# A change to a kernel

A Trainium2 kernel in Tile. Each change is traced through the code before it is run; then its result is given, and at the end why.

## The inputs

From the reference program:

~~~python
D_MODEL = 1024
BATCH = 1
SEQ = 2048
DEPTH = 1
N_MIXERS = 4
D_FF = 4 * D_MODEL
RMS_EPS = 1e-6
CONV_KERNEL = 31
SHORT_CONV = 3
FOX_HEADS = 16
FOX_HEAD_DIM = D_MODEL // FOX_HEADS
Q_BLOCK = 128
GLA_HEADS = 4
GLA_DK = D_MODEL // 2
GLA_DV = D_MODEL
GLA_DK_HEAD = GLA_DK // GLA_HEADS
GLA_DV_HEAD = GLA_DV // GLA_HEADS
GLA_GATE_RANK = 16
GLA_TAU = 16.0
GLA_CHUNK = 64
kernel_name = "interleaved_conv_fox_gla_hybrid"
_drawn_inputs = setup_inputs
def setup_inputs(seed: int = 0) -> dict:
    key = jax.random.key(seed)
    ks = iter(jax.random.split(key, 40))
    f32 = jnp.float32
    def nrm(shape, scale):
        return jax.random.normal(next(ks), shape, f32) * scale
    def gain(shape):
        return 1.0 + nrm(shape, 0.05)
    nA, nB, nC, nD = (_layers_of(m) for m in range(N_MIXERS))
    D = D_MODEL
    return {
        "x": nrm((BATCH, SEQ, D), 1.0),
        "mix_norm": gain((DEPTH, D)),
        "mlp_norm": gain((DEPTH, D)),
        "mlp_w1": nrm((DEPTH, D, D_FF), D ** -0.5),
        "mlp_w2": nrm((DEPTH, D_FF, D), D_FF ** -0.5),
        "a_w_in": nrm((nA, D, 2 * D), D ** -0.5),
        "a_b_in": nrm((nA, 2 * D), 0.02),
        "a_conv_w": nrm((nA, CONV_KERNEL, D), CONV_KERNEL ** -0.5),
        "a_conv_b": nrm((nA, D), 0.02),
        "a_ln_g": gain((nA, D)),
        "a_ln_b": nrm((nA, D), 0.02),
        "a_w_out": nrm((nA, D, D), D ** -0.5),
        "a_b_out": nrm((nA, D), 0.02),
        "b_w_in": nrm((nB, D, 3 * D), D ** -0.5),
        "b_conv_w": nrm((nB, SHORT_CONV, D), SHORT_CONV ** -0.5),
        "b_w_out": nrm((nB, D, D), D ** -0.5),
        "c_w_qkv": nrm((nC, D, 3 * D), D ** -0.5),
        "c_q_norm": gain((nC, FOX_HEAD_DIM)),
        "c_k_norm": gain((nC, FOX_HEAD_DIM)),
        "c_w_f": nrm((nC, D, FOX_HEADS), 0.1 * D ** -0.5),
        "c_b_f": 2.0 + nrm((nC, FOX_HEADS), 1.0),
        "c_w_out": nrm((nC, D, D), D ** -0.5),
        "d_w_in": nrm((nD, D, 2 * GLA_DK + 2 * GLA_DV), D ** -0.5),
        "d_w_g1": nrm((nD, D, GLA_GATE_RANK), D ** -0.5),
        "d_w_g2": nrm((nD, GLA_GATE_RANK, GLA_DK), GLA_GATE_RANK ** -0.5),
        "d_b_g": nrm((nD, GLA_DK), 0.02),
        "d_o_norm": gain((nD, GLA_DV_HEAD)),
        "d_w_out": nrm((nD, GLA_DV, D), GLA_DV ** -0.5),
    }
def setup_inputs(seed=0):
    import zlib
    import numpy as np
    out = dict(_drawn_inputs(seed))
    spreads = {}
    factors = {'a_b_in': 4.834, 'a_conv_b': 2.802, 'a_ln_b': 5.095, 'a_b_out': 3.09}
    for name, (base, spread) in spreads.items():
        noise = np.random.default_rng([zlib.crc32(name.encode()), seed]).standard_normal(out[name].shape)
        drawn = base * np.exp(spread * noise) if base else spread * noise
        out[name] = __import__('jax').numpy.asarray(drawn.astype(out[name].dtype))
    for name, factor in factors.items():
        out[name] = (out[name] * factor).astype(out[name].dtype)
    return out
~~~

## The kernel

This version passes the check below.

~~~python
from contextlib import ExitStack
import numpy as np
import concourse.bass as bass
import concourse.tile as tile
from concourse import mybir
from concourse._compat import with_exitstack
from concourse.masks import make_identity
F32 = mybir.dt.float32
F32R = mybir.dt.float32r
AF = mybir.ActivationFunctionType
ALU = mybir.AluOpType
PSUM = bass.MemoryType.PSUM
P = 128
D = 1024
S = 2048
F = 4096
TAPS = 31
HALO = TAPS - 1
EPS = 1e-6
T = 512
NB = S // T
KD = D // P
NF = F // P
G = 4
NG = NF // G
WAIT, GAP, LATE = 7, 9, 2
EARLY = 12
N_LD = {"in": 4, "out": 2}
START = ((8, 6), (18, 6))
HT = HALO + T
V_MIX, V_BIN, V_CB, V_LG, V_LB, V_BO, V_MLP = 0, 8, 24, 32, 40, 48, 56
NV = 64
@with_exitstack
def conformer_mlp(ctx: ExitStack, tc, xT, w_in, w_out, w1, w2, vecs, conv_w, outT):
    nc = tc.nc
    pool = lambda name, **k: ctx.enter_context(tc.tile_pool(name=name, **k))
    const = pool("const", bufs=1)
    dram = pool("dram", bufs=1, space=bass.MemoryType.DRAM)
    psl = pool("psl", bufs=1, space=PSUM)
    front = ctx.enter_context(ExitStack())
    acts = sb = front.enter_context(tc.tile_pool(name="sb", bufs=1))
    n_act, n_tmp = 2 * KD, 4
    psp = front.enter_context(tc.tile_pool(name="psp", bufs=5, space=PSUM))
    psc = front.enter_context(tc.tile_pool(name="psc", bufs=2, space=PSUM))
    vec = const.tile([P, NV], F32, name="vec")
    nc.sync.dma_start(vec, vecs)
    cw = const.tile([P, KD, TAPS], F32, name="cw")
    nc.sync.dma_start(cw, conv_w)
    ident = const.tile([P, P], F32, name="ident")
    make_identity(nc, ident)
    nc.vector.tensor_scalar_mul(ident, ident, float(D))
    inv = const.tile([P, P], F32, name="inv")
    nc.vector.memset(inv, 1.0 / D)
    inv_r = const.tile([P, P], F32R, name="inv_r")
    nc.scalar.copy(inv_r, inv)
    mhalf = const.tile([P, NB], F32, name="mhalf")
    nc.gpsimd.memset(mhalf, -0.5)
    def v(col):
        return vec[:, col : col + 1]
    def halves(hl, src, eng):
        nc.scalar.copy(hl[:, 0, :], src)
        eng.tensor_sub(hl[:, 1, :], src, hl[:, 0, :].bitcast(F32))
    def act_tile():
        return acts.tile([P, 2, T], F32R, name="act", tag="act", bufs=n_act)
    def hid_tile():
        return sb.tile([P, 2, T], F32R, name="hid", tag="hid", bufs=2 * G)
    def act_split(src, eng=nc.vector):
        hl = act_tile()
        halves(hl, src, eng)
        return hl
    def hid_split(src, eng=nc.vector):
        hl = hid_tile()
        halves(hl, src, eng)
        return hl
    def raw_w():
        return sb.tile([P, KD * P], F32, name="raw", tag="raw", bufs=2)
    def w_tile():
        return sb.tile([P, 2, KD * P], F32R, name="w", tag="w", bufs=3)
    def load_w2(g, m, eng=nc.vector):
        raw, hl = raw_w(), w_tile()
        nc.sync.dma_start(raw.rearrange("p (s c) -> p s c", s=4), w2[g // 2, m // 4][:, :, g % 2, m // 2 % 2, :])
        halves(hl, raw, eng)
        def w(x, k, a):
            at = (2 * x + k % 2) * 2 * P + k // 2 * P
            return hl[:, a, at : at + P]
        return w
    def load_w(src, eng=nc.vector):
        raw, hl = raw_w(), w_tile()
        nc.sync.dma_start(raw, src)
        halves(hl, raw, eng)
        return lambda k, a: hl[:, a, k * P : (k + 1) * P]
    tasks = []
    def poll():
        for t in list(tasks):
            t[1] -= 1
            while t[1] <= 0:
                n = next(t[0], None)
                if n is None:
                    tasks.remove(t)
                    break
                t[1] = n
    def spawn(gen):
        tasks.append([gen, 1])
        return tasks[-1]
    def finish(t):
        for _ in t[0]:
            pass
        if t in tasks:
            tasks.remove(t)
    def mm(ps, w, xs):
        for k, x in enumerate(xs):
            for i, (a, b) in enumerate(((0, 0), (0, 1), (1, 0))):
                nc.tensor.matmul(
                    ps,
                    lhsT=w(k, a),
                    rhs=x[:, b, :],
                    start=k == 0 and i == 0,
                    stop=k == len(xs) - 1 and i == 2,
                )
            poll()
    def bank():
        return psp.tile([P, T], F32, name="ps", tag="ps")
    def halo_tile():
        return sb.tile([P, HT], F32, name="h", tag="h", bufs=2 * KD)
    def tmp(name, ln=False):
        return sb.tile([P, T], F32, name=name, tag="lt" if ln else "t", bufs=3 if ln else n_tmp)
    def stream(name, src, n=T, tag="st"):
        t = sb.tile([P, HT], F32, name=name, tag=tag, bufs=3)
        nc.sync.dma_start(t[:, :n], src)
        return t[:, :n]
    def x_tile(k, b):
        return stream("xt", xT[k * P : (k + 1) * P, b * T : (b + 1) * T])
    def stat_buf(ln, name, dtype):
        tag, bufs = ("lstat", 3) if ln else ("stat", 4)
        return sb.tile([P, T], dtype, name=name, tag=tag, bufs=bufs)
    class Stats:
        def __init__(self, ln, eng=nc.gpsimd):
            self.ln, self.eng, self.acc = ln, eng, None
        def bank(self):
            return psl.tile([P, T], F32, name="lps", tag="lps")
        def buf(self, name, dtype=F32):
            return stat_buf(self.ln, name, dtype)
        def add(self, k, t, eng=None):
            eng = eng or self.eng
            if k == 0:
                self.acc = t
            elif k == 1:
                out = self.buf("acc")
                eng.tensor_add(out, self.acc, t)
                self.acc = out
            else:
                eng.tensor_add(self.acc, self.acc, t)
        def add_square(self, k, t, eng=None):
            q = tmp("sq", self.ln)
            nc.scalar.activation(q, t, AF.Square)
            self.add(k, q, eng)
        def mean(self):
            with tc.high_priority():
                pm = self.bank()
                nc.tensor.matmul(pm, lhsT=inv, rhs=self.acc, start=True, stop=True)
                out = self.buf("mean")
                nc.scalar.copy(out, pm)
            return out
        def token_rstd(self):
            pv = self.bank()
            for t in range(T // P):
                nc.tensor.matmul(
                    pv[:, t : t + 1],
                    lhsT=self.acc[:, t * P : (t + 1) * P],
                    rhs=inv[:, 0:1],
                    start=True,
                    stop=True,
                )
            with tc.high_priority():
                var = sb.tile([P, T // P], F32, name="var", tag="var", bufs=2)
                nc.vector.tensor_scalar_add(var, pv[:, : T // P], EPS)
                r = sb.tile([P, T // P], F32, name="r", tag="r", bufs=2)
                nc.gpsimd.tensor_tensor(r, var, mhalf, op=ALU.pow)
                rr = sb.tile([P, 2, T // P], F32R, name="rr", tag="rr", bufs=2)
                nc.vector.tensor_copy(rr[:, 0, :], r)
                nc.vector.tensor_sub(rr[:, 1, :], r, rr[:, 0, :].bitcast(F32))
                dg = []
                for i in range(2):
                    dg.append(self.buf("dg", F32R))
                    for t in range(T // P):
                        half = rr[:, i, t : t + 1].bitcast(F32)
                        nc.vector.tensor_scalar_mul(dg[i][:, t * P : (t + 1) * P], ident, half)
            return dg
        def spread(self, dg):
            pr = self.bank()
            for i in range(2):
                nc.tensor.matmul(pr, lhsT=inv_r, rhs=dg[i], start=i == 0, stop=i == 1)
            with tc.high_priority():
                out = self.buf("rstd")
                nc.scalar.copy(out, pr)
            return out
        def rstd(self):
            with tc.high_priority():
                return self.spread(self.token_rstd())
        def rstd_later(self, wait, gap):
            yield wait
            dg = self.token_rstd()
            yield gap
            return self.spread(dg)
    def x_kept(k, b):
        t = halo_tile()[:, :T]
        nc.sync.dma_start(t, xT[k * P : (k + 1) * P, b * T : (b + 1) * T])
        return t
    def scaled(k, x):
        hl = act_tile()
        nc.scalar.mul(hl[:, 0, :], x, v(V_MIX + k))
        nc.vector.scalar_tensor_tensor(
            hl[:, 1, :], x, v(V_MIX + k), hl[:, 0, :].bitcast(F32), ALU.mult, ALU.subtract
        )
        return hl
    def normed(k, x, rs, sp):
        xn = tmp("xn")
        nc.vector.scalar_tensor_tensor(xn, x, v(V_MIX + k), rs, ALU.mult, ALU.mult)
        return sp(xn)
    tails = [const.tile([P, HALO], F32, name=f"tail{j}") for j in range(KD)]
    spill = [[dram.tile([P, HALO + T], F32, name=f"spill{j}_{i}") for i in range(2)] for j in range(KD)]
    conv_out = [[dram.tile([P, T], F32, name=f"conv{j}_{i}") for i in range(2)] for j in range(KD)]
    def glu_weights(j, eng=nc.gpsimd):
        return [load_w(w_in[c], eng) for c in (j, KD + j)]
    def glu_weights_early(j, eng):
        out = []
        for c in (j, KD + j):
            raw = raw_w()
            nc.sync.dma_start(raw, w_in[c])
            hl = [hid_split(raw[:, h * T : (h + 1) * T], eng) for h in range(2)]
            out.append(lambda k, a, hl=hl: hl[k // 4][:, a, k % 4 * P : (k % 4 + 1) * P])
        return out
    def glu_mm(w, xs):
        pa, pg = bank(), bank()
        mm(pa, w[0], xs)
        mm(pg, w[1], xs)
        return pa, pg
    def glu(j, b, pa, pg, rs=None):
        sg = tmp("sg")
        if rs is None:
            nc.scalar.activation(sg, pg, AF.Sigmoid, bias=v(V_BIN + KD + j))
        else:
            nc.vector.tensor_mul(sg, pg, rs)
            nc.scalar.activation(sg, sg, AF.Sigmoid, bias=v(V_BIN + KD + j))
            ar = tmp("ar")
            nc.vector.tensor_mul(ar, pa, rs)
            pa = ar
        keep = b < 2
        h = halo_tile() if keep else sb.tile([P, HT], F32, name="hs", tag="st", bufs=3)
        nc.vector.scalar_tensor_tensor(h[:, HALO : HALO + T], pa, v(V_BIN + j), sg, ALU.add, ALU.mult)
        if b == 0:
            nc.gpsimd.memset(h[:, :HALO], 0.0)
        else:
            nc.scalar.copy(h[:, :HALO], tails[j])
        if b < NB - 1:
            nc.scalar.copy(tails[j], h[:, T : T + HALO])
        if not keep:
            nc.sync.dma_start(spill[j][b - 2], h[:, : HALO + T])
        return h
    def conv(j, h):
        acc = psc.tile([P, T], F32, name="cacc", tag="cacc")
        nc.vector.tensor_scalar(acc, h[:, 0:T], cw[:, j, 0:1], v(V_CB + j), ALU.mult, ALU.add)
        for k in range(1, TAPS):
            out = acc if k < TAPS - 1 else h[:, HALO : HALO + T]
            nc.vector.scalar_tensor_tensor(out, h[:, k : k + T], cw[:, j, k : k + 1], acc, ALU.mult, ALU.add)
        return h[:, HALO : HALO + T]
    def normalised(j, xc, rs):
        y = tmp("y", True)
        nc.vector.tensor_mul(y, xc, rs)
        s = tmp("s", True)
        nc.scalar.activation(s, y, AF.Silu, scale=v(V_LG + j), bias=v(V_LB + j))
        return s
    def conv_kept(hs):
        st = Stats(True)
        for j in range(KD):
            st.add(j, conv(j, hs[j]))
        return st
    def ln_kept(hs, st):
        mu = st.mean()
        for j in range(KD):
            xc = hs[j][:, HALO : HALO + T]
            nc.vector.tensor_sub(xc, xc, mu)
            st.add_square(j, xc, nc.vector)
        rs = st.rstd()
        return [act_split(normalised(j, hs[j][:, HALO : HALO + T], rs)) for j in range(KD)]
    def ln_spilled(i):
        st = Stats(True)
        for j in range(KD):
            c = conv(j, stream("hc", spill[j][i], HT, "hc"))
            st.add(j, c)
            nc.sync.dma_start(conv_out[j][i], c)
        mu = st.mean()
        for j in range(KD):
            c = stream("c", conv_out[j][i], tag="hc")
            nc.vector.tensor_sub(c, c, mu)
            st.add_square(j, c, nc.vector)
            nc.sync.dma_start(conv_out[j][i], c)
        rs = st.rstd()
        for j in range(KD):
            s = normalised(j, stream("xc", conv_out[j][i], tag="hc"), rs)
            nc.sync.dma_start(conv_out[j][i], s)
    def project(b, ss, eng=nc.vector):
        x2, xs = [], []
        st = Stats(False)
        for m in range(KD):
            w = load_w(w_out[m], eng)
            ps = bank()
            mm(ps, w, ss)
            o = halo_tile()[:, :T]
            nc.vector.scalar_tensor_tensor(o, ps, v(V_BO + m), x_tile(m, b), ALU.add, ALU.add)
            x2.append(o)
            st.add_square(m, o)
        def norm():
            rs = yield from st.rstd_later(WAIT, GAP)
            for m in range(KD):
                xn = tmp("xn2")
                nc.vector.scalar_tensor_tensor(xn, x2[m], v(V_MLP + m), rs, ALU.mult, ALU.mult)
                xs.append(act_split(xn))
                yield 1
        return x2, xs, spawn(norm())
    def mlp_up(g, xs, eng=nc.vector):
        hid = [[] for _ in xs]
        for j in range(G):
            w = load_w(w1[g * G + j], eng)
            for i, x in enumerate(xs):
                ps = bank()
                mm(ps, w, x)
                r = tmp("relu")
                nc.scalar.activation(r, ps, AF.Relu)
                s = tmp("s2")
                nc.scalar.activation(s, r, AF.Square)
                hid[i].append(hid_split(s))
        return hid
    def mlp_down(g, blocks, hid, x2, eng=nc.vector):
        for m in range(KD):
            if m % 2 == 0:
                w = load_w2(g, m, eng)
            for i, b in enumerate(blocks):
                ps = bank()
                mm(ps, lambda k, a: w(m % 2, k, a), hid[i])
                nc.vector.tensor_add(x2[i][m], x2[i][m], ps)
                if g == NG - 1:
                    nc.gpsimd.dma_start(outT[m * P : (m + 1) * P, b * T : (b + 1) * T], x2[i][m])
    def mlp(g, blocks, x2, xs, eng=nc.vector):
        mlp_down(g, blocks, mlp_up(g, xs, eng), x2, eng)
    xs, hs = {b: [] for b in range(NB)}, {0: [], 1: []}
    raws, first = [raw_w(), raw_w()], [w_tile(), w_tile()]
    x0 = []
    for k in range(KD):
        x0.append(x_kept(k, 0))
        if k % 4 == 0:
            for i in range(2):
                part = slice(k * P, (k + 4) * P)
                nc.sync.dma_start(raws[i][:, part], w_in[i * KD][:, part])
                halves(first[i][:, :, part], raws[i][:, part], nc.vector)
        xs[0].append(scaled(k, x0[k]))
    ws = [[lambda k, a, hl=hl: hl[:, a, k * P : (k + 1) * P] for hl in first]]
    def start(b, x, out):
        st = Stats(False, nc.vector)
        for k in range(KD):
            st.add_square(k, x[k])
        rs = yield from st.rstd_later(*START[b])
        out.append(rs)
        if b:
            for k in range(KD):
                xs[b].append(normed(k, x[k], rs, act_split))
                yield 1
    rs0 = []
    t0 = spawn(start(0, x0, rs0))
    poll()
    ws.append(glu_weights_early(1, nc.vector))
    x1 = [x_kept(k, 1) for k in range(KD)]
    pss = [glu_mm(ws[0], xs[0])]
    t1 = spawn(start(1, x1, []))
    ws.append(glu_weights_early(2, nc.gpsimd))
    pss.append(glu_mm(ws[1], xs[0]))
    finish(t0)
    hs[0] += [glu(j, 0, *pss[j], rs0[0]) for j in range(2)]
    hs[0].append(glu(2, 0, *glu_mm(ws[2], xs[0]), rs0[0]))
    finish(t1)
    hs[1] += [glu(j, 1, *glu_mm(ws[j], xs[1])) for j in range(3)]
    def late(b, sp):
        st = Stats(False)
        for k in range(KD):
            st.add_square(k, x_tile(k, b))
            yield LATE
        rs = yield from st.rstd_later(WAIT, GAP)
        for k in range(KD):
            xs[b].append(normed(k, x_tile(k, b), rs, lambda t: sp(t, nc.gpsimd)))
            yield LATE
    t2 = spawn(late(2, hid_split))
    for j in range(3, KD):
        w = glu_weights(j)
        hs[0].append(glu(j, 0, *glu_mm(w, xs[0]), rs0[0]))
        if j == 6:
            finish(t2)
            t3 = spawn(late(3, act_split))
        hs[1].append(glu(j, 1, *glu_mm(w, xs[1])))
    finish(t3)
    def glu_late(j):
        w = glu_weights(j)
        for b in (2, 3):
            glu(j, b, *glu_mm(w, xs[b]))
    for j in range(KD - 1):
        glu_late(j)
    ss = ln_kept(hs[0], conv_kept(hs[0]))
    a2, a, t = project(0, ss, nc.gpsimd)
    glu_late(KD - 1)
    finish(t)
    for g in range(4):
        mlp(g, [0], [a2], [a], nc.gpsimd)
    hid = mlp_up(4, [a], nc.gpsimd)
    ss = ln_kept(hs[1], conv_kept(hs[1]))
    b2, b, t = project(1, ss, nc.gpsimd)
    mlp_down(4, [0], hid, [a2], nc.gpsimd)
    finish(t)
    for g in range(5):
        mlp(g, [1], [b2], [b], nc.gpsimd if g == 0 else nc.vector)
    for g in range(5, NG):
        mlp(g, [0, 1], [a2, b2], [a, b])
    for i in range(2):
        ln_spilled(i)
    front.close()
    def reopened(name, stack, **k):
        return stack.enter_context(tc.tile_pool(name=name, bufs=1, reuse_waits="tile", **k))
    psp = reopened("psb", ctx, space=PSUM)
    low, wts, high, mid, top, sb = [reopened(n, ctx) for n in ("low", "wts", "high", "mid", "top", "sb2")]
    taken = [0]
    def act_pair(name="act"):
        n = taken[0] % 14
        taken[0] += 1
        side, pool_, bufs = ("high", high, 6) if n < 6 else ("low", low, 8)
        return pool_.tile([P, 2, 2, T], F32R, name=name, tag=side, bufs=bufs)
    class Split:
        def __init__(self):
            self.pairs = []
        def add(self, src):
            k = len(self.parts())
            if k % 2 == 0:
                self.pairs.append([act_pair(), 0])
            self.pairs[-1][1] += 1
            halves(self.parts()[k], src, nc.vector)
        def add_pair(self, src):
            t = act_pair()
            self.pairs.append([t, 2])
            nc.scalar.copy(t[:, 0], src)
            nc.vector.tensor_sub(t[:, 1], src, t[:, 0].bitcast(F32))
        def parts(self):
            return [t[:, :, i, :] for t, n in self.pairs for i in range(n)]
    def mid_tile(name):
        return mid.tile([P, T], F32, name=name, tag="m", bufs=3)
    def tmp(name, ln=False):
        return mid_tile(name)
    def pair(name):
        return sb.tile([P, 2, T], F32, name=name, tag="pair", bufs=4)
    def stat_buf(ln, name, dtype):
        return sb.tile([P, 2, T], dtype, name=name, tag="pair", bufs=4)[:, 0, :]
    def pair_tile(name):
        return pair(name)[:, 0, :]
    def xbank():
        return psp.tile([P, T], F32, name="px", tag="ps", bufs=3)
    def ybank():
        return psp.tile([P, T], F32, name="py", tag="py", bufs=2)
    def zbank():
        return psp.tile([P, T], F32, name="pz", tag="pz", bufs=2)
    def w_split(src, eng=nc.vector):
        n = src.shape[-1]
        tag, bufs = ("wq", 2) if n == 2 * T else ("wh", 4)
        hl = wts.tile([P, 2, n], F32R, name="w", tag=tag, bufs=bufs)
        nc.scalar.copy(hl[:, 0, :n], src)
        eng.tensor_sub(hl[:, 1, :n], src, hl[:, 0, :n].bitcast(F32))
        return hl
    def raw_wq(src):
        t = top.tile([P, 2 * T], F32, name="rawq", tag="rawq", bufs=4)
        nc.sync.dma_start(t if src.shape == t.shape else t.rearrange("p (k q c) -> p k q c", k=2, q=2), src)
        return t
    def sum_tile(name):
        return mid.tile([P, 2 * T], F32, name=name, tag="s", bufs=2)
    def wide(name, tag="out"):
        return wts.tile([P, 2, T], F32, name=name, tag=tag, bufs=N_LD[tag])
    def loaded(src, name="ld"):
        t = wide(name, "in")
        if len(src.shape) == 2:
            t = t[:, 0, :]
        nc.sync.dma_start(t, src)
        return t
    def product(ps, hl, xs, offs, first=True):
        n = len(xs)
        for k, (off, x) in enumerate(zip(offs, xs)):
            for i, (a, b) in enumerate(((0, 0), (0, 1), (1, 0))):
                nc.tensor.matmul(
                    ps,
                    lhsT=hl[:, a, off : off + P],
                    rhs=x[:, b, :],
                    start=first and k == 0 and i == 0,
                    stop=k == n - 1 and i == 2,
                    skip_group_check=True,
                )
            poll()
    x2_pairs = [[dram.tile([P, 2, T], F32, name=f"x2_{b}_{m}") for m in range(KD // 2)] for b in range(2)]
    def x2d(b, m):
        return x2_pairs[b][m // 4 * 2 + m % 2][:, m // 2 % 2, :]
    def load_plain(src):
        raw = raw_wq(src)
        hl = w_split(raw)
        return lambda k, a: hl[:, a, k * P : (k + 1) * P]
    def project_spilled(b, ss, norm, w0=None):
        st = Stats(False)
        for m in range(KD):
            w = w0 if w0 and m == 0 else load_plain(w_out[m])
            ps = xbank()
            mm(ps, w, ss)
            xt = loaded(xT[m * P : (m + 1) * P, (b + 2) * T : (b + 3) * T], "xt")
            o = wide("x2")[:, 0, :]
            nc.vector.scalar_tensor_tensor(o, ps, v(V_BO + m), xt, ALU.add, ALU.add)
            nc.sync.dma_start(x2d(b, m), o)
            st.add_square(m, o)
        return spawn(norm(st))
    def x_normed(b, m, rs, xn):
        x = loaded(x2d(b, m), "x2")
        nc.vector.scalar_tensor_tensor(xn, x, v(V_MLP + m), rs, ALU.mult, ALU.mult)
        return xn
    HK = KD // 2
    form = {n: Split() for n in ("B11", "B21", "B22", "T1", "T2", "T3", "T4")}
    n0 = [None] * HK
    def norm_first(st):
        rs = yield from st.rstd_later(WAIT, GAP)
        for k in range(HK):
            if k == 0:
                first = act_pair("n0").bitcast(F32)
                n0[:2] = first[:, 0], first[:, 1]
            elif k > 1:
                n0[k] = sum_tile("n0").rearrange("p (y c) -> p y c", y=2)
            for y in range(2):
                form["B11" if y == 0 else "B21"].add(x_normed(0, y * HK + k, rs, n0[k][:, y, :]))
                yield 1
    def norm_second(st):
        rs = yield from st.rstd_later(WAIT, GAP)
        for k in range(HK):
            b11, b21 = n0[k][:, 0, :], n0[k][:, 1, :]
            b12 = x_normed(1, k, rs, mid_tile("n1"))
            t1, t2 = mid_tile("t1"), mid_tile("t2")
            nc.vector.tensor_sub(t1, b12, b11)
            b22 = x_normed(1, HK + k, rs, b11)
            nc.vector.tensor_sub(t2, b22, t1)
            form["T2"].add(t2)
            form["T1"].add(t1)
            yield 4
            nc.vector.tensor_sub(b12, b22, b12)
            form["T3"].add(b12)
            nc.vector.tensor_sub(b21, b21, t2)
            yield 4
        for k in range(HK):
            form["B22"].add(n0[k][:, 0, :])
            form["T4"].add(n0[k][:, 1, :])
            yield 4
    def second_input(i):
        ss = Split()
        for j in range(KD):
            ss.add(loaded(conv_out[j][i], "s"))
        return ss.parts()
    with tc.high_priority():
        w0 = load_plain(w_out[0])
        ss = second_input(0)
    ta = project_spilled(0, ss, norm_first, w0)
    tb = project_spilled(1, second_input(1), norm_second)
    finish(ta)
    NQ = NF // 2
    HIDDEN = ("B11", "B21", "B22", "B12")
    hid_d = [dram.tile([P, 4, 4, T], F32, name=f"hid_{g}") for g in range(NQ // 4)]
    IN_ORDER = [k * P for k in range(HK)]
    def added(ps, t, out):
        nc.vector.tensor_add(out, ps, t)
        return out
    def squared_relu(c, src=None):
        nc.scalar.activation(c, c if src is None else src, AF.Relu)
        nc.scalar.activation(c, c, AF.Square)
        return c
    class Quad:
        def __init__(self, q):
            self.q, self.early = q, False
        def keep(self, n, t):
            i = HIDDEN.index(n)
            nc.gpsimd.dma_start(hid_d[self.q // 4][:, self.q % 4, i : i + t.shape[1], :], t)
        def product(self, ps, half, n, first=True):
            w, off = half
            product(ps, w, form[n].parts(), [off + k for k in IN_ORDER], first)
        def high(self):
            self.a1 = raw_wq(w1[2 * self.q])
            self.x = xbank()
        def split_high(self):
            w = w_split(self.a1)
            self.w11, self.w12 = (w, 0), (w, T)
        def sums(self):
            a2 = raw_wq(w1[2 * self.q + 1])
            a11, a12, a21, a22 = self.a1[:, :T], self.a1[:, T:], a2[:, :T], a2[:, T:]
            self.s = sum_tile("s")
            s2, s1 = self.s[:, :T], self.s[:, T:]
            nc.vector.tensor_add(s1, a21, a22)
            nc.vector.tensor_sub(s2, s1, a11)
            nc.vector.tensor_sub(a21, a11, a21)
            self.s4, self.a2, self.s2 = a12, a2, s2
        def split_sums(self):
            w = w_split(self.s)
            self.ws2, self.ws1 = (w, 0), (w, T)
        def split_low(self):
            self.ws3 = w_split(self.a2[:, :T]), 0
        def split_last(self):
            nc.vector.tensor_sub(self.s4, self.s4, self.s2)
            self.ws4 = w_split(self.s4), 0
            self.w22 = w_split(self.a2[:, T:]), 0
        def p1(self):
            self.product(self.x, self.w11, "B11")
            self.c1 = pair_tile("p1")
            nc.scalar.copy(self.c1, self.x)
        def p2(self):
            y = ybank()
            self.product(y, self.w12, "B21")
            self.ca = wide("ca", "in")
            squared_relu(added(y, self.c1, self.ca[:, 0, :]))
        def leave(self):
            self.early = dram.tile([P, T], F32, name=f"p1_{self.q}")
            nc.gpsimd.dma_start(self.early, self.c1)
            self.keep("B11", self.ca[:, :1, :])
        def resume(self):
            self.high()
            self.ca = wide("ca", "in")
            self.c1 = self.ca[:, 1, :]
            nc.sync.dma_start(self.c1, self.early)
        def copied(self, ps, name):
            t = pair_tile(name)
            if self.early:
                return added(ps, self.c1, t)
            nc.scalar.copy(t, ps)
            return t
        def p6(self):
            self.product(self.x, self.ws2, "T2", first=bool(self.early))
            self.u2 = self.copied(self.x, "u2")
        def p5(self):
            self.z = zbank()
            self.product(self.z, self.ws1, "T1")
            self.c5 = self.copied(self.z, "p5")
        def p7(self):
            self.product(self.x, self.ws3, "T3", first=False)
            self.cb = wide("cb")
            squared_relu(added(self.x, self.c5, self.cb[:, 0, :]))
        def p3(self):
            self.product(self.z, self.ws4, "B22", first=False)
            squared_relu(added(self.z, self.u2, self.cb[:, 1, :]))
            self.keep("B22", self.cb)
        def p4(self):
            self.product(self.x, self.w22, "T4", first=False)
            c21 = self.ca[:, 1, :]
            if self.early:
                squared_relu(added(self.x, self.c1, c21))
            else:
                squared_relu(c21, self.x)
            if self.early:
                self.keep("B21", self.ca[:, 1:, :])
            else:
                self.keep("B11", self.ca)
    quads = [Quad(q) for q in range(NQ)]
    for u in quads[:EARLY]:
        u.high()
        u.split_high()
        u.p1()
        u.p2()
        u.leave()
    finish(tb)
    last = None
    for u in quads:
        if u.early:
            u.resume()
            u.sums()
        else:
            u.high()
            u.split_high()
            u.sums()
            u.p1()
        if last:
            last.p3()
        u.split_sums()
        if not u.early:
            u.p2()
        u.split_low()
        u.p6()
        u.split_last()
        if last:
            last.p4()
        u.p5()
        u.p7()
        last = u
    last.p3()
    last.p4()
    def hidden(g):
        out = {n: Split() for n in form}
        raws = []
        for k in range(0, 4, 2):
            raw = {}
            for n in HIDDEN:
                if n in ("B11", "B12"):
                    raw[n] = wide("ld", "in")
                else:
                    raw[n] = wts.tile([P, 2, T], F32, name="ld", tag="wh", bufs=4)
                nc.sync.dma_start(raw[n], hid_d[g][:, k : k + 2, HIDDEN.index(n), :])
            raws.append(raw)
        for r in raws:
            out["B11"].add_pair(r["B11"])
        for r in raws:
            out["B21"].add_pair(r["B21"])
            nc.vector.tensor_sub(r["B11"], r["B12"], r["B11"])
        for r in raws:
            nc.vector.tensor_sub(r["B12"], r["B22"], r["B12"])
            t2 = wide("t2")
            nc.vector.tensor_sub(t2, r["B22"], r["B11"])
            out["T2"].add_pair(t2)
            nc.vector.tensor_sub(r["B21"], r["B21"], t2)
        for n, t in (("T1", "B11"), ("T3", "B12"), ("B22", "B22"), ("T4", "B21")):
            for r in raws:
                out[n].add_pair(r[t])
        return {n: t.parts() for n, t in out.items()}
    def blocks(g, o):
        a11, a12, a21, a22 = [raw_wq(w2[g, o][:, i]) for i in range(4)]
        s1, s2 = sum_tile("s1"), sum_tile("s2")
        yield w_split(a11)
        yield w_split(a12)
        nc.vector.tensor_add(s1, a21, a22)
        nc.vector.tensor_sub(s2, s1, a11)
        yield w_split(s2)
        nc.vector.tensor_sub(a21, a11, a21)
        yield w_split(s1)
        nc.vector.tensor_sub(a12, a12, s2)
        yield w_split(a21)
        yield w_split(a12)
        yield w_split(a22)
    def both(tiles, hs, w, first=True):
        for i, ps in enumerate(tiles):
            product(ps, w, hs, [k // 2 * T + i * 2 * P + k % 2 * P for k in range(4)], first)
    steps = NG // 2
    h = hidden(0)
    for g in range(steps):
        end = g == steps - 1
        for o in range(2):
            def base(x, n):
                t = wide("x2")
                nc.sync.dma_start(t, x2_pairs[n][2 * o + x])
                return t
            def kept(ts, name, x, n):
                t = pair(name)
                x2 = base(x, n) if end else None
                for i, ps in enumerate(ts):
                    if end:
                        nc.vector.tensor_add(t[:, i, :], ps, x2[:, i, :])
                    else:
                        nc.scalar.copy(t[:, i, :], ps)
                return t
            def out(x, n, t, ts=()):
                for i, ps in enumerate(ts):
                    nc.vector.tensor_add(t[:, i, :], ps, t[:, i, :])
                if not end:
                    nc.gpsimd.dma_start(x2_pairs[n][2 * o + x], t, accum_op=ALU.add)
                    return
                for i in range(2):
                    m = 4 * o + 2 * i + x
                    nc.sync.dma_start(outT[m * P : (m + 1) * P, (n + 2) * T : (n + 3) * T], t[:, i, :])
            ws = blocks(g, o)
            px, py, pz = [[f() for _ in range(2)] for f in (xbank, ybank, zbank)]
            w = [next(ws) for _ in range(3)]
            both(px, h["B11"], w[0])
            p1 = kept(px, "p1", 0, 0)
            w.append(next(ws))
            both(py, h["B21"], w[1])
            out(0, 0, p1, py)
            w.append(next(ws))
            both(px, h["T2"], w[2], first=False)
            u2 = kept(px, "u2", 0, 1)
            w.append(next(ws))
            both(pz, h["T1"], w[3])
            p5 = kept(pz, "p5", 1, 1)
            w.append(next(ws))
            both(px, h["T3"], w[4], first=False)
            out(1, 1, p5, px)
            both(pz, h["B22"], w[5], first=False)
            out(0, 1, u2, pz)
            both(px, h["T4"], w[6], first=False)
            out(1, 0, kept(px, "c", 1, 0))
            if o == 0 and not end:
                nxt = hidden(g + 1)
        h = nxt
def _tiles(w, group, side=1):
    k, m = w.shape
    t = w.reshape(k // (group * P), group, P, m // (side * P), side, P).transpose(0, 3, 2, 4, 1, 5)
    return np.ascontiguousarray(t.reshape(k // (group * P), m // (side * P), P, side * group * P))
def _cols(a):
    return a.reshape(-1, P).T
def kernel(**inputs):
    import concourse.bacc as bacc
    from concourse.bass_utils import run_bass_kernel_spmd
    a = {k: np.asarray(v) for k, v in inputs.items()}
    arrays = {
        "xT": np.ascontiguousarray(a["x"][0].T),
        "w_in": _tiles(a["a_w_in"][0], KD)[0],
        "w_out": _tiles(a["a_w_out"][0], KD)[0],
        "w1": _tiles(a["mlp_w1"][0], KD)[0],
        "w2": np.ascontiguousarray(
            a["mlp_w2"][0].reshape(NG // 2, 2, 2, 2, P, 2, 2, 2, P).transpose(0, 5, 4, 7, 3, 1, 6, 2, 8)
        ).reshape(NG // 2, 2, P, 4, 2, 2, 2 * P),
        "vecs": np.ascontiguousarray(
            np.concatenate(
                [
                    _cols(a[n][0])
                    for n in ("mix_norm", "a_b_in", "a_conv_b", "a_ln_g", "a_ln_b", "a_b_out", "mlp_norm")
                ],
                axis=1,
            )
        ),
        "conv_w": np.ascontiguousarray(a["a_conv_w"][0].reshape(TAPS, KD, P).transpose(2, 1, 0)),
    }
    nc = bacc.Bacc("TRN2", target_bir_lowering=False, num_devices=1, dynamic_dma_scratch_size=4096)
    args = [
        nc.dram_tensor(f"in_{n}", x.shape, mybir.dt.from_np(x.dtype), kind="ExternalInput").ap()
        for n, x in arrays.items()
    ]
    args.append(nc.dram_tensor("outT", (D, S), F32, kind="ExternalOutput").ap())
    with tile.TileContext(nc) as tc:
        conformer_mlp(tc, *args)
    r = run_bass_kernel_spmd(nc, [{f"in_{n}": x for n, x in arrays.items()}], core_ids=[0])
    return np.ascontiguousarray(r.results[0]["outT"].T)[None]
~~~

## The check

Each version is built for the chip and then run in the instruction-level simulator with its race detector on. The run must end, and the outputs must be finite and agree with the reference within bounds. A version can fail by a data race, a semaphore race, a deadlock, NaN or inf, wrong values, a read of memory that it has not written, or a refusal by the build. The simulator fills memory that was never written with NaN and refuses most reads of bytes that still belong to an earlier tile. Tile gives a tile its slot at its first write; tiles of one tag take their slots in the order in which the code first writes them, while other ready work may be reordered; a deadlock over slots is found when the kernel is built.

## Change 1, to the kernel above

~~~diff
--- before.py
+++ after.py
@@ -659,6 +659,45 @@
                 self.keep("B21", self.ca[:, 1:, :])
             else:
                 self.keep("B11", self.ca)
+    def hidden(g, out):
+        raws = []
+        for k in range(0, 4, 2):
+            raw = {}
+            for n in HIDDEN:
+                if n in ("B11", "B12"):
+                    raw[n] = wide("ld", "in")
+                else:
+                    raw[n] = wts.tile([P, 2, T], F32, name="ld", tag="wh", bufs=4)
+                nc.sync.dma_start(raw[n], hid_d[g][:, k : k + 2, HIDDEN.index(n), :])
+            raws.append(raw)
+        out.update({n: Split() for n in form})
+        def split(n, t):
+            for r in raws:
+                out[n].add_pair(r[t])
+        def sub(t, a, b):
+            for r in raws:
+                if t not in r:
+                    r[t] = wide("t2")
+                nc.vector.tensor_sub(r[t], r[a], r[b])
+        yield
+        split("B11", "B11")
+        sub("B11", "B12", "B11")
+        yield
+        split("B21", "B21")
+        sub("T2", "B22", "B11")
+        yield
+        split("T2", "T2")
+        yield
+        split("T1", "B11")
+        sub("B12", "B22", "B12")
+        yield
+        split("T3", "B12")
+        sub("B21", "B21", "T2")
+        yield
+        split("B22", "B22")
+        yield
+        split("T4", "B21")
+        yield
     quads = [Quad(q) for q in range(NQ)]
     for u in quads[:EARLY]:
         u.high()
@@ -667,8 +706,12 @@
         u.p2()
         u.leave()
     finish(tb)
-    last = None
+    last, h = None, {}
     for u in quads:
+        end = u is quads[-1]
+        if end:
+            coming = hidden(0, h)
+            next(coming)
         if u.early:
             u.resume()
             u.sums()
@@ -680,45 +723,30 @@
         if last:
             last.p3()
         u.split_sums()
+        if end:
+            next(coming)
         if not u.early:
             u.p2()
         u.split_low()
+        if end:
+            next(coming)
         u.p6()
         u.split_last()
+        if end:
+            next(coming)
         if last:
             last.p4()
         u.p5()
+        if end:
+            next(coming)
         u.p7()
+        if end:
+            next(coming)
         last = u
     last.p3()
+    next(coming)
     last.p4()
-    def hidden(g):
-        out = {n: Split() for n in form}
-        raws = []
-        for k in range(0, 4, 2):
-            raw = {}
-            for n in HIDDEN:
-                if n in ("B11", "B12"):
-                    raw[n] = wide("ld", "in")
-                else:
-                    raw[n] = wts.tile([P, 2, T], F32, name="ld", tag="wh", bufs=4)
-                nc.sync.dma_start(raw[n], hid_d[g][:, k : k + 2, HIDDEN.index(n), :])
-            raws.append(raw)
-        for r in raws:
-            out["B11"].add_pair(r["B11"])
-        for r in raws:
-            out["B21"].add_pair(r["B21"])
-            nc.vector.tensor_sub(r["B11"], r["B12"], r["B11"])
-        for r in raws:
-            nc.vector.tensor_sub(r["B12"], r["B22"], r["B12"])
-            t2 = wide("t2")
-            nc.vector.tensor_sub(t2, r["B22"], r["B11"])
-            out["T2"].add_pair(t2)
-            nc.vector.tensor_sub(r["B21"], r["B21"], t2)
-        for n, t in (("T1", "B11"), ("T3", "B12"), ("B22", "B22"), ("T4", "B21")):
-            for r in raws:
-                out[n].add_pair(r[t])
-        return {n: t.parts() for n, t in out.items()}
+    next(coming)
     def blocks(g, o):
         a11, a12, a21, a22 = [raw_wq(w2[g, o][:, i]) for i in range(4)]
         s1, s2 = sum_tile("s1"), sum_tile("s2")
@@ -735,12 +763,15 @@
         yield w_split(a22)
     def both(tiles, hs, w, first=True):
         for i, ps in enumerate(tiles):
-            product(ps, w, hs, [k // 2 * T + i * 2 * P + k % 2 * P for k in range(4)], first)
+            product(ps, w, hs.parts(), [k // 2 * T + i * 2 * P + k % 2 * P for k in range(4)], first)
     steps = NG // 2
-    h = hidden(0)
     for g in range(steps):
         end = g == steps - 1
+        coming, later = iter(()), {}
         for o in range(2):
+            if o == 1 and not end:
+                coming = hidden(g + 1, later)
+                next(coming)
             def base(x, n):
                 t = wide("x2")
                 nc.sync.dma_start(t, x2_pairs[n][2 * o + x])
@@ -769,24 +800,29 @@
             both(px, h["B11"], w[0])
             p1 = kept(px, "p1", 0, 0)
             w.append(next(ws))
+            next(coming, None)
             both(py, h["B21"], w[1])
             out(0, 0, p1, py)
             w.append(next(ws))
+            next(coming, None)
             both(px, h["T2"], w[2], first=False)
             u2 = kept(px, "u2", 0, 1)
             w.append(next(ws))
+            next(coming, None)
             both(pz, h["T1"], w[3])
             p5 = kept(pz, "p5", 1, 1)
             w.append(next(ws))
+            next(coming, None)
             both(px, h["T3"], w[4], first=False)
             out(1, 1, p5, px)
+            next(coming, None)
             both(pz, h["B22"], w[5], first=False)
             out(0, 1, u2, pz)
+            next(coming, None)
             both(px, h["T4"], w[6], first=False)
             out(1, 0, kept(px, "c", 1, 0))
-            if o == 0 and not end:
-                nxt = hidden(g + 1)
-        h = nxt
+            next(coming, None)
+        h = later
 def _tiles(w, group, side=1):
     k, m = w.shape
     t = w.reshape(k // (group * P), group, P, m // (side * P), side, P).transpose(0, 3, 2, 4, 1, 5)
~~~

### Trace

1. Hunks in order.
- `hidden` becomes a generator `hidden(g, out)` placed before the quads. Its first segment loads eight raw tiles: four from tag "in" (bufs 4) and four from tag "wh" (bufs 4). Seven later segments hold the subtractions and the `add_pair` splits, which take `act_pair` tiles (tags "high", 6, and "low", 8).
- In the quad loop, the last quad calls `next(coming)` before `high`, after `split_sums`, `split_low`, `split_last`, `p5` and `p7`. After the loop, one call follows `last.p3()` and one follows `last.p4()`.
- `both` takes `hs.parts()`.
- In the output loop, `hidden(g + 1, later)` is started at `o == 1` and stepped between products. `h = later` replaces `nxt`.

2. Segment count. The yields give: (1) loads; (2) split B11, then B11 = B12−B11; (3) split B21, then T2; (4) split T2; (5) split T1, then B12 = B22−B12; (6) split T3, then B21 −= T2; (7) split B22; (8) split T4. The last quad makes six calls in the loop and two after, eight in all. In the output loop there is one call at the start and seven `next(coming, None)`. Both counts match.

3. Data read by the first loads. `hid_d[0]` holds quads 0 to 3, all below `EARLY` = 12. Their B11 goes out in `leave`, and B22, B12 and B21 in `p3` and `p4` of their second pass, four quads or more before quad 15. Since the generator starts at quad 15 (NQ = 32/2 = 16), every slice is written earlier in the code, and Tile tracks the DRAM tile. No stale read arises here.

4. Arithmetic. The old code formed T1 = B12−B11, T3 = B22−B12, T2 = B22−T1, T4 = B21−T2. The new `sub("T2", "B22", "B11")` runs after B11 holds T1, and `sub("B12", "B22", "B12")` and `sub("B21", "B21", "T2")` keep the same operands. The values are unchanged.

5. Tag "wh" in the quad loop. `w_split` gives "wh" whenever the width is not 2*T. `split_low` does `self.ws3 = w_split(self.a2[:, :T]), 0`, and `split_last` makes `ws4` and `w22`, each of width T. So a quad takes three "wh" tiles. First-write order around the end is: ws3(14), ws4(14), w22(14), then, from `next(coming)` at the top of quad 15, B21_0, B22_0, B21_1, B22_1, then ws3(15), ws4(15), w22(15).
The four raws get slots: one is free, ws3(14) is released by `p7` of quad 14, ws4(14) by `last.p3()`, and w22(14) by `last.p4()` in iteration 15. Those two products of quad 14 need nothing from the new tiles. After that all four "wh" slots hold raws, so ws3(15) must wait for one of the raws to be released.

6. When is a "wh" raw released? B22 is read by segment 3, segment 5 and finally `split("B22", "B22")` in segment 7. B21 is read by segments 3 and 6 and finally `split("T4", "B21")` in segment 8. The earliest release is thus a segment-7 split, of B22_0 or B22_1. Could that split run without ws3(15)? That depends on the act slots.

7. Act pairs counted by `taken`. `second_input(0)` takes 0 to 3 and `second_input(1)` 4 to 7. `norm_first` takes 8 (n0), 9 B11a, 10 B21a, 11 B11b, 12 B21b. `norm_second` takes 13 T2a, 14 T1a, 15 T3a, 16 T2b, 17 T1b, 18 T3b, 19 B22a, 20 T4a, 21 B22b, 22 T4b.
Numbers mod 14 below 6 are "high". The six "high" slots therefore hold T1a, T3a, T2b, T1b, T3b, B22a during the quads.
The new hidden starts at 23 (mod 14 = 9): B11 23, 24 and B21 25, 26 are low. T2 is 27 low and 28 high. T1 is 29, 30 high. T3 is 31, 32 high. B22 is 33 high, 34 low. T4 is 35, 36 low.

8. High slots in quad 15. The old forms are used by every quad, so each is released by its last product in quad 15: T2b by `p6`, T1a and T1b by `p5`, T3a and T3b by `p7`, B22a by `p3`.
Tiles 28, 29, 30 take the three slots freed by `p6` and `p5`, whose weights ws2 and ws1 are in "wq" and need no "wh". Tile 31, the new T3, needs a fourth slot. That comes from `p7(15)` or `p3(15)` only, since 28 to 30 are read by the later output products.
`p7` does `self.product(self.x, self.ws3, "T3", first=False)`, which needs ws3(15). `p3` does `self.product(self.z, self.ws4, "B22", first=False)`, which needs ws4(15), written after ws3(15) in the same tag.

9. Closing the loop. ws3(15) needs a "wh" slot held by a raw. The earliest raw release needs a B22 split, into tile 33 or tile 34. Tile 33 is first written after 31 and 32 in tag "high", and these need `p7(15)` or `p3(15)`; tile 34 is first written after 23 to 27 in tag "low", which take the slots that `p1`, `p2` and `p6` free, so it needs `p3(15)` or `p4(15)`. Those need ws3(15), ws4(15) or w22(15), and ws4(15) and w22(15) are written after ws3(15) in the same tag. Can reordering break it? The "wh" order puts the raw loads before ws3(15), because segment 1 precedes `split_low` in the code, and the "high" order is fixed likewise. Every edge is a data dependency or a slot of a fixed tag order, so no reordering of other work helps. In the earlier version the loads stood after `last.p4()`, when ws3, ws4 and w22 of quad 15 already had their slots.

10. Tag "in" at the same place. The four B11 and B12 raws come before `ca` of quad 15, which is written in `p2`. The fourth raw waits for ca(14), released by `p4(14)` and its store. B11 raws are released by the T1 split, which needs tiles 29 and 30, freed by `p6` and `p5`. Neither of these products reads `ca`, so this tag only delays.

11. Output loop. `blocks` splits widths of 2*T, tag "wq", so "wh" carries only raws there. The generator's splits follow the products that free each form, in the same sequence of pairs. The "out" tag (2) gets the two T2 raws, held until segment 6, while `end` is false and `base` is not called; with `end` true the generator is empty. No second fault appears.

12. Weighing. The loads of segment 1 overfill "wh" ahead of the last quad's own three tiles, and the release of those loads waits on that quad's products. The cycle does not depend on timing. The forecast is a deadlock over slots, found when the kernel is built.

Verdict before the run: it deadlocks (chance of passing: 4 in 100).

### Result

The version deadlocked.

~~~text
DeadlockException: Deadlock detected!
Tile rawq_12521 (needed by I-12522, InstDMACopy from kernel.py::475) is waiting for a slot of tag 'rawq' (without tag= or offset=, a tile's tag is its name) of pool 'top' (bufs=4); all of that tag's slots are held by rawq_12296, rawq_12302, rawq_12517, rawq_12519.
Tile w_12366 (needed by I-12367, InstTensorCopy from kernel.py::470) is waiting for a slot of tag 'wh' of pool 'wts' (bufs=4); all of that tag's slots are held by ld_12282, ld_12284, ld_12290, ld_12292.
Tile act_12487 (needed by I-12488, InstTensorCopy from kernel.py::446) is waiting for a slot of tag 'low' of pool 'low' (bufs=8); all of that tag's slots are held by act_10455, act_10502, act_10505, act_12341, act_12344, act_12369, act_12372, act_12400.
Tile act_12460 (needed by I-12461, InstTensorCopy from kernel.py::446) is waiting for a slot of tag 'high' of pool 'high' (bufs=6); all of that tag's slots are held by act_10243, act_10364, act_10452, act_12403, act_12436, act_12439.
Tile ld_12748 (needed by I-12749, InstDMACopy from kernel.py::671) is waiting for a slot of tag 'in' of pool 'wts' (bufs=4); all of that tag's slots are held by ca_12362, ld_12286, ld_12294, ld_12742.
If the tiles on a line above must be live at the same time, raise bufs= for their tag or give some of them another tag.
  line 861, in kernel: with tile.TileContext(nc) as tc:
~~~

## Trying a fix

Step 9 found it: `w_12366`, quad 15's `ws3`, waits for "wh", whose holders `ld_12282`, `ld_12284`, `ld_12290`, `ld_12292` are the four raws. The other four lines follow from it. A repair must let quad 15 write its "wh" tiles before segment 1 loads.

~~~diff
--- before.py
+++ after.py
@@ -712,5 +712,4 @@
         if end:
             coming = hidden(0, h)
-            next(coming)
         if u.early:
             u.resume()
@@ -724,11 +723,7 @@
             last.p3()
         u.split_sums()
-        if end:
-            next(coming)
         if not u.early:
             u.p2()
         u.split_low()
-        if end:
-            next(coming)
         u.p6()
         u.split_last()
@@ -747,5 +742,6 @@
     next(coming)
     last.p4()
-    next(coming)
+    for _ in coming:
+        pass
     def blocks(g, o):
         a11, a12, a21, a22 = [raw_wq(w2[g, o][:, i]) for i in range(4)]
~~~

Segment 1 now follows `split_last`, so `ws3`, `ws4`, `w22` and `ca` of quad 15 precede the raws. Segment 3, with the two "out" tiles, follows `p7`, which writes `cb` first. Quad 15 then waits for no tile of `hidden`, and its products free all fourteen act slots. Segments 5 to 8 drain after `last.p4()`. No pool grows. The remaining risk is a fault in the output loop, whose seven later steps match the products that free each form. Chance of passing: 90 in 100.

The patched version passed the check.

The run confirms that the patched order builds and gives right values; it was not run on a chip. The patch cures the cycle. It gives up part of the overlap in code order: segment 1 starts after `split_last` instead of before `u.high()`, and segments 5 to 7 move behind `last.p4()`, where segment 8 already stood. The sentence "A repair must let quad 15 write its "wh" tiles before segment 1 loads" is too strict. It is enough that the raws do not fill "wh" ahead of `ws3`, so a fifth "wh" slot or another tag for the raws would also break this cycle, if the memory has room. The "in" loads of segment 1 could likely stay early, with only the "wh" loads moved. The release of the B11 raws would then also wait for the B22 loads, which wait for `p7`, `p3` and `p4` of quad 15, and none of those products reads `ca`. None of these variants was run.

## Why change 1 failed

The deciding rule is the tag order that Tile fixes, stated with the check, together with the code's `bufs=4` for "wh": a tile gets its slot only after every earlier tile of its tag has got one, and it waits while all four slots are held. In the first kernel `h = hidden(0)` stood after `last.p4()`, which protected these lines. The build stops while ordering instructions, so no program reaches a chip.

The trace in hindsight. The forecast was right, by the real cause. Steps 5 to 9 decided it, chiefly step 8's "Tile 31, the new T3, needs a fourth slot". On "low" the message shows three old tiles, likely T4a, B22b and T4b, with likely two B11, two B21 and one T2. The "in" line bears out step 10: `ca_12362` holds a slot, so that tag did let it in. Step 11's finding on the output loop could not be tested by the failing build; the patched version keeps that loop as it is and passed.

To carry over. When loads are moved ahead of a tag's remaining users, count that tag's slots in code order, and check whether the first release of a load needs an instruction whose own operand stands behind the loads in the same tag.
